# A change to a kernel

A Trainium2 kernel in Tile. Each change is traced through the code before it is run; then its result is given, and at the end why.

## The inputs

From the reference program:

~~~python
D_MODEL = 1024
BATCH = 1
SEQ = 256
DEPTH = 2
D_FF = 4 * D_MODEL
NORM_EPS = 1e-6
N_EVEN = (DEPTH + 1) // 2
N_ODD = DEPTH // 2
GDN_HEADS = 8
GDN_HEAD_DIM = 64
GDN_WIDTH = GDN_HEADS * GDN_HEAD_DIM
GDN_CONV = 4
GDN_CHUNK = 64
SC_WIDTH = D_MODEL - GDN_WIDTH
SC_CONV = 3
EVEN_IN = 4 * GDN_WIDTH + 2 * GDN_HEADS + 3 * SC_WIDTH
NSA_HEADS = 16
NSA_HEAD_DIM = D_MODEL // NSA_HEADS
NSA_KV_GROUPS = 4
NSA_HPG = NSA_HEADS // NSA_KV_GROUPS
NSA_KV_WIDTH = NSA_KV_GROUPS * NSA_HEAD_DIM
CMP_BLOCK = 32
CMP_STRIDE = 16
CMP_HIDDEN = 256
SEL_BLOCK = 64
N_SELECT = 16
WINDOW = 512
Q_BLOCK = 128
ODD_IN = NSA_HEADS * NSA_HEAD_DIM + 6 * NSA_KV_WIDTH + 3 * NSA_HEADS
ROPE_THETA = 500000.0
ROPE_DIM = NSA_HEAD_DIM // 4
kernel_name = 'hybrid_gdn_shortconv_nsa_trunk'
_drawn_inputs = setup_inputs
def setup_inputs(seed: int = 0) -> dict:
    key = jax.random.key(seed)
    ks = jax.random.split(key, 24)
    f32 = jnp.float32
    def nrm(k, shape, scale):
        return jax.random.normal(k, shape, f32) * scale
    def gain(k, shape):
        return 1.0 + 0.01 * jax.random.normal(k, shape, f32)
    dt = jnp.exp(jax.random.uniform(ks[9], (N_EVEN, GDN_HEADS), f32, math.log(1e-3), math.log(0.1)))
    return {
        'x': nrm(ks[0], (BATCH, SEQ, D_MODEL), 1.0),
        'mix_norm': gain(ks[1], (DEPTH, D_MODEL)),
        'mlp_norm': gain(ks[2], (DEPTH, D_MODEL)),
        'w_up': nrm(ks[3], (DEPTH, D_MODEL, D_FF), D_MODEL ** -0.5),
        'w_down': nrm(ks[4], (DEPTH, D_FF, D_MODEL), D_FF ** -0.5),
        'final_norm': gain(ks[5], (D_MODEL,)),
        'ev_w_in': nrm(ks[6], (N_EVEN, D_MODEL, EVEN_IN), D_MODEL ** -0.5),
        'ev_qkv_conv': nrm(ks[7], (N_EVEN, GDN_CONV, 3 * GDN_WIDTH), GDN_CONV ** -0.5),
        'ev_a_log': jnp.log(jax.random.uniform(ks[8], (N_EVEN, GDN_HEADS), f32, 1.0, 16.0)),
        'ev_dt_bias': dt + jnp.log(-jnp.expm1(-dt)),
        'ev_o_norm': gain(ks[10], (N_EVEN, GDN_HEAD_DIM)),
        'ev_sc_conv': nrm(ks[11], (N_EVEN, SC_CONV, SC_WIDTH), SC_CONV ** -0.5),
        'ev_w_out': nrm(ks[12], (N_EVEN, GDN_WIDTH + SC_WIDTH, D_MODEL), D_MODEL ** -0.5),
        'od_w_in': nrm(ks[13], (N_ODD, D_MODEL, ODD_IN), D_MODEL ** -0.5),
        'od_cmp_pos': nrm(ks[14], (N_ODD, CMP_BLOCK, NSA_HEAD_DIM), 0.1),
        'od_cmp_k_w1': nrm(ks[15], (N_ODD, CMP_BLOCK * NSA_HEAD_DIM, CMP_HIDDEN), (CMP_BLOCK * NSA_HEAD_DIM) ** -0.5),
        'od_cmp_k_w2': nrm(ks[16], (N_ODD, CMP_HIDDEN, NSA_HEAD_DIM), CMP_HIDDEN ** -0.5),
        'od_cmp_v_w1': nrm(ks[17], (N_ODD, CMP_BLOCK * NSA_HEAD_DIM, CMP_HIDDEN), (CMP_BLOCK * NSA_HEAD_DIM) ** -0.5),
        'od_cmp_v_w2': nrm(ks[18], (N_ODD, CMP_HIDDEN, NSA_HEAD_DIM), CMP_HIDDEN ** -0.5),
        'od_w_out': nrm(ks[19], (N_ODD, NSA_HEADS * NSA_HEAD_DIM, D_MODEL), D_MODEL ** -0.5),
    }
def setup_inputs(seed=0):
    import zlib
    import numpy as np
    out = dict(_drawn_inputs(seed))
    spreads = {}
    factors = {'mix_norm': 11.58,
     'mlp_norm': 155.218,
     'final_norm': 157.98,
     'ev_o_norm': 200.0,
     'od_cmp_pos': 200.0,
     'od_cmp_k_w1': 23.24,
     'od_cmp_k_w2': 23.472,
     'od_w_in': 7.627,
     'od_cmp_v_w1': 8.0,
     'od_cmp_v_w2': 8.0,
     'od_w_out': 7.572}
    for name, (base, spread) in spreads.items():
        noise = np.random.default_rng([zlib.crc32(name.encode()), seed]).standard_normal(out[name].shape)
        drawn = base * np.exp(spread * noise) if base else spread * noise
        out[name] = jnp.asarray(drawn.astype(out[name].dtype))
    for name, factor in factors.items():
        out[name] = (out[name] * factor).astype(out[name].dtype)
    return out
~~~

## The kernel

This version passes the check below. Parts that the changes do not touch are left out, as marked.

~~~python
from contextlib import ExitStack
import numpy as np
import concourse.bass as bass
import concourse.bacc as bacc
import concourse.tile as tile
from concourse import mybir
from concourse.bass_utils import run_bass_kernel_spmd
F32 = mybir.dt.float32
F32R = mybir.dt.float32r
BF16 = mybir.dt.bfloat16
I32 = mybir.dt.int32
AF = mybir.ActivationFunctionType
OP = mybir.AluOpType
AX = mybir.AxisListType
PSUM = bass.MemoryType.PSUM
D = 1024
T = 256
KT = D // 128
# ... lines 19 to 21 left out
CH = 4096
UN = 1024
# ... lines 24 to 26 left out
STORE, GST = (0, 2, 4, 6, 8), (2,)
# ... lines 28 to 34 left out
TICK, BUSY = 10240 / 3, 1500.0
MAIN, SPLIT, SHARE, LIMIT, FLOOR, CAP, SPARE = 9, 0.5, 0.5, 300, -1500.0, 4000.0, 1
ORDER1 = ('kk', 'q0', 'kc', 'vg', 'cmp', 'q1', 'wo')
def _fm(w, ko):
    a = w.reshape(KT, 128, 4, 128)
    a = a.transpose(1, 0, 2, 3) if ko else a.transpose(1, 2, 0, 3)
    return a.reshape(128, CH)
def _plan():
    w = UN, (1,) * 4
    l1 = []
    for k in ORDER1:
        l1 += {'vg': [(560, (1,) * 8)], 'cmp': [(0, (UN,) * 8)], 'wo': [w, w]}.get(k, [w])
    return [(UN // 2, FIRST), (528, (1,) * 8)] + [w] * 7 + [w] * 16 + l1 + [w] * 16
def _layout(i):
    ev = i['ev_w_in'][0]
    od = i['od_w_in'][0]
    chunks = []
    seg = lambda w, a, b: w[:, a:b]
    tok = lambda w: w.reshape(KT, 128, -1).transpose(1, 0, 2).reshape(128, -1)
    first = [_fm(seg(ev, 512, 1024), not TOK_FIRST)]
    first.append(tok(np.concatenate([seg(ev, 1536, 1792), seg(ev, 2048, 2056),
                                      seg(ev, 1792, 2048), seg(ev, 2056, 2064)], axis=1)))
    chunks.extend(first[::-1] if TOK_FIRST else first)
# ... lines 58 to 65 stand in the diff
            chunks.append(_fm(up[:, c * 512:(c + 1) * 512], c == 0))
        d4 = dn.reshape(32, 128, 8, 128).transpose(2, 1, 0, 3)
        for m in range(8):
            chunks.append(d4[m].reshape(128, CH))
    mlp(0)
    part = {'kc': [_fm(seg(od, 1024, 1536), ORDER1[0] == 'kc')]}
    ks, vs, kw, vw = [od[:, a:a + 256] for a in (1536, 1792, 2048, 2304)]
    kk = np.stack([ks.reshape(D, 2, 128), kw.reshape(D, 2, 128)], axis=2)
    part['kk'] = [_fm(kk.reshape(D, 512), ORDER1[0] == 'kk')]
    gl = od[:, 2560:].reshape(D, 4, 4, 3).transpose(0, 3, 2, 1).reshape(D, 48)
    vg = np.concatenate([vs, gl[:, :24], vw, gl[:, 24:]], axis=1)
    part['vg'] = [tok(vg)]
    part['cmp'] = [np.stack([i[n][0].reshape(16, 128, 256) for n in ('od_cmp_k_w1', 'od_cmp_v_w1')], axis=2)
                   .transpose(1, 0, 2, 3).reshape(128, 2 * CH)]
    q = od[:, :1024].reshape(D, 2, 2, 4, 64).transpose(0, 3, 1, 2, 4).reshape(D, 1024)
# ... lines 81 to 87 stand in the diff
    par = {}
    col = lambda v: v.reshape(-1, 128).T
    rep = lambda v: np.broadcast_to(v.reshape(1, -1), (128, v.size))
    par['wn'] = np.concatenate([col(v) for v in (i['mix_norm'][0], i['mlp_norm'][0], i['mix_norm'][1],
                                                 i['mlp_norm'][1], i['final_norm'])], axis=1)
    par['ident'] = np.eye(128)
    par['hsel'] = np.kron(np.eye(2), np.ones((64, 1)))
    par['taps'] = i['ev_qkv_conv'][0].reshape(4, 12, 128).transpose(2, 1, 0).reshape(128, 48)
# ... lines 96 to 101 left out
    par['lvl'] = np.concatenate([((b[:, None] // s) % 2 == 1) & (c[None, :] // s == b[:, None] // s - 1)
                                 for s in (1, 2, 4, 8, 16)], axis=1)
    par['i32'] = b[:, None] == c[None, :]
    par['onorm'] = rep(i['ev_o_norm'][0])
    par['sctap'] = i['ev_sc_conv'][0].reshape(3, 4, 128).transpose(2, 1, 0).reshape(128, 12)
# ... lines 107 to 109 left out
    one, zero = np.ones((48, T)), np.zeros((48, T))
    par['rc'] = np.tile(np.concatenate([cs, cs, one]), (2, 1))
# ... lines 112 to 116 left out
    par['pos'] = i['od_cmp_pos'][0].reshape(16, 2, 64).transpose(1, 2, 0).reshape(128, 16)
    for nm, k in (('w2k', 'od_cmp_k_w2'), ('w2v', 'od_cmp_v_w2')):
        par[nm] = i[k][0].reshape(2, 128, 64).transpose(1, 0, 2).reshape(128, 128)
# ... lines 120 to 122 left out
    for k, v in par.items():
# ... lines 124 to 126 left out
        parts.append(v)
    xt = i['x'][0].reshape(T, KT, 128).transpose(2, 1, 0).reshape(128, KT * T)
    c32 = lambda a: np.ascontiguousarray(a, dtype=np.float32)
    flat = []
    for c, (n, split) in zip(chunks, _plan(), strict=True):
        for per in split:
            k = per * n or per
            flat.append(np.ravel(c[:, :k]))
            c = c[:, k:]
    return c32(np.concatenate(flat)), c32(xt), c32(np.concatenate(parts, axis=1)), off
class Order:
    OUT = {None: 0.0, 'PE': 175.0, 'V': 10.0, 'A': 10.0, 'G': 10.0, 'D': 1200.0}
    IN = {'PE': 43.0, 'V': 23.0, 'A': 23.0, 'G': 68.0, 'D': 60.0}
    OVER = {'PE': 0.0, 'V': 80.0, 'A': 95.0, 'G': 40.0, 'D': 0.0}
    def __init__(self, banks):
        self.free = {k: 1500.0 for k in self.IN}
# ... lines 143 to 149 stand in the diff
        c = self.cur
        if prio is None:
            prio = 1 if c is None or c.prio in (MAIN, SPLIT) else c.prio
        s = Stream(gen, prio, c)
        self.streams.append(s)
        self._next(s, None)
    def flag(self, name):
        self.flags.setdefault(name, self._now())
    def _now(self):
        c = self.cur
        return max(c.hold, c.t + self.OUT[c.last])
    def release(self, bank):
        self.banks.append((self._now(), self.held.pop(id(bank))[0]))
    def give(self, name):
        self.tokens[name].append(self._now())
    def _lag(self, s, eng):
        return 0.0 if eng == s.last else self.OUT[s.last] + self.IN[eng]
    def spend(self, eng, cost, cols=0.0, port=False):
        c = self.cur
        start = max(self.free[eng], c.hold + self.IN[eng], c.t + self._lag(c, eng))
        if eng == 'PE':
            tick = int(start / TICK)
            if self.cols.get(tick - 1, 0.0) < BUSY:
                cost *= 2
            self.cols[tick] = self.cols.get(tick, 0.0) + cols
            gap = min(start - self.free[eng], 3000.0)
            self.debt = min(max(FLOOR, self.debt + SHARE * 2.4 * (cost + gap) - cols), CAP)
        elif eng == 'G':
            start = max(start, self.port[2])
            self.port[:2] = start, start + cost
        elif port:
            if self.port[0] - cost < start < self.port[1]:
                start = self.port[1]
            self.port[2] = start + cost
# ... lines 184 to 189 stand in the diff
    def _next(self, s, value):
        prev, self.cur = self.cur, s
        try:
            s.want = s.gen.send(value)
        except StopIteration:
            self.streams.remove(s)
        self.cur = prev
    def _start(self, s):
        w = s.want
        if isinstance(w, str):
            return max(self.free[w], s.hold + self.IN[w], s.t + self._lag(s, w)), w
        if isinstance(w, dict):
            now = lambda e: max(self.free[e], s.hold + self.IN[e], s.t + self._lag(s, e))
            e = min(w, key=lambda e: now(e) + w[e])
            return now(e), e
        if w[0] == 'flag':
            at = self.flags.get(w[1])
        elif w[0] == 'bank':
            k = self.spare if s.prio == MAIN else 0
            at = sorted(self.banks)[k][0] if len(self.banks) > k else None
        else:
            at = min(self.tokens.setdefault(w[1], [0.0] * w[2]), default=None)
        return None if at is None else max(s.t, s.hold, at), at
    def run(self):
        while self.streams:
            best = None
            for i, s in enumerate(self.streams):
                t, at = self._start(s)
                prio = -1 if s.prio == MAIN and self.debt > self.limit else s.prio
                if t is not None:
                    key = t + (0.0 if isinstance(s.want, tuple) else YIELD[min(int(prio), 2)]), prio, i
                    if best is None or key < best[0]:
                        best = key, s, at
            assert best, [s.want for s in self.streams]
            _, s, at = best
            w, value = s.want, None
            if isinstance(w, (str, dict)):
                value = at
            else:
                s.hold = max(s.hold, at)
                if w[0] == 'bank':
                    slot = min(self.banks)
# ... lines 232 to 237 stand in the diff
class Stream:
    def __init__(self, gen, prio, parent):
        self.gen, self.prio, self.want = gen, prio, None
        self.t, self.last, self.hold = (parent.t, parent.last, parent.hold) if parent else (0.0, None, 0.0)
TABLES = {AF.Exp: ('e',), AF.Ln: ('l',), AF.Silu: ('s',), AF.Tanh: ('e', 's')}
class Timed:
    def __init__(self, order, name, eng):
        self.order, self.name, self.eng = order, name, eng
    def __getattr__(self, op):
        f = getattr(self.eng, op)
        def call(*a, **k):
            r = f(*a, **k)
            self.order.spend(self.name, *self.cost(op, a, k))
# ... lines 251 to 266 left out
    def other(self, op, a, k, aps, size):
# ... lines 268 to 288 left out
        need = TABLES.get(a[2] if op == 'activation' else None)
        swap = 0.0
        if need and self.order.table not in need:
            self.order.table, swap = need[0], 1283.0
        return (swap + (150 if aps[1].space == PSUM else 188) + 0.85 * n + 95 * isinstance(k.get('scale'), bass.AP)
                + 190 * ('accum_out' in k)),
# ... lines 295 to 301 stand in the diff
    with ExitStack() as ctx, tc.manual_schedule():
        _build(ctx, nc, tc, wts, xin, parin, out, off)
def view(bank, *shape):
    v = bank[:, :int(np.prod(shape))]
    names = "abcd"[:len(shape)]
    return v.rearrange("p (%s) -> p %s" % (" ".join(names), " ".join(names)), **dict(zip(names, shape)))
def _build(ctx, nc, tc, wts, xin, parin, out, off):
    e = Ctx()
    order = e.order = Order(8)
    V, A, PE, G = e.eng = [Timed(order, n, x) for n, x in (('V', nc.vector), ('A', nc.scalar), ('PE', nc.tensor),
                                                           ('G', nc.gpsimd))]
    e.nc, e.tc, e.off = nc, tc, off
    spawn, flag, release = order.spawn, order.flag, order.release
    pool = lambda name, bufs=1, **k: ctx.enter_context(tc.tile_pool(name=name, bufs=bufs, **k))
    const = pool("const")
    stage = pool("stage", SB)
    unitp = pool("unit")
    actp = pool("act", 1)
    tmp = e.tmp = pool("tmp", 2)
    psum = pool("ps", space=PSUM)
    order.get_bank = lambda i: psum.tile([128, 512], F32, name=f"b{i}")
    npar = off['rc'][0]
    par = const.tile([128, npar], F32, name="par")
# ... lines 325 to 335 stand in the diff
        b = yield BANK
        for _ in range(WARM):
            yield 'PE'
            PE.matmul(b, w[:, :128], w, start=True, stop=True)
        release(b)
    pieces, units, left, raw, place = [], [], [], [], []
    at = slot = 0
    for n, split in _plan():
        fits = 2 if 0 < n * max(split) <= UN // 2 else 1
        for j in range(len(split)):
            place.append((slot + j // fits, j % fits * (UN // 2)))
        slot = place[-1][0] + 1
        left += [0] * (slot - len(left))
        for per in split:
            if n:
                units += [(len(pieces), u * n, n) for u in range(per)]
            else:
                raw.append(len(pieces))
            left[place[len(pieces)][0]] += per
            pieces.append((at, per * n or per))
            at += 128 * pieces[-1][1]
    staged, made, taken = {}, {}, [0]
    def get(dst, src, k, name):
        yield 'D'
        nc.sync.dma_start(dst, src)
        order.spend('D', k * 512 / 330)
        flag(name)
# ... lines 363 to 366 left out
    def loads():
        cut = off['ident'][0]
        before = {P2: [get(par[:, cut:], parin[:, cut:npar], npar - cut, 'par2')],
                  RT: [get(e.rtab, parin[:, npar:].rearrange("p (a t) -> p a t", a=2), 2 * T, 'rtab')]}
# ... lines 371 to 373 left out
        before[HEAD] = head + before.get(HEAD, [])
        for p, (pos, k) in enumerate(pieces):
            for g in before.get(p, ()):
                yield from g
            slot, o = place[p]
# ... lines 379 to 385 left out
    def splits(first):
        for i in range(first, len(units), 2):
# ... lines 388 to 393 left out
            hi = unitp.tile([128, UN + 64], F32R, name=f"uh{i % UB}", tag=f"uh{i % UB}")[:, 32:32 + UN]
            lo = unitp.tile([128, UN + 64], F32R, name=f"ul{i % UB}")[:, :UN]
# ... lines 396 to 408 left out
        G.dma_start(lo.bitcast(F32), src, accum_op=OP.add)
        order.later(DLAT)
        split_done(i)
    def split_done(i):
        slot = place[units[i][0]][0]
# ... lines 414 to 417 left out
    def unit(keep=1):
        n = taken[0]
        taken[0] += 1
        if n >= keep:
            flag(f'ud{n - keep}')
        yield 'flag', f'u{n}'
        return made[n]
# ... lines 425 to 429 left out
    e.unit, e.unit_done = unit, lambda back: flag(f'ud{taken[0] - back}')
    P = e.P = lambda k: par[:, off[k][0]:off[k][0] + off[k][1]]
# ... lines 432 to 453 left out
    def mm256(acc, hi, lo, xh, xl, first, last):
        PE.matmul(acc, hi, xh, start=first, stop=False)
        PE.matmul(acc, hi, xl, start=False, stop=False)
        PE.matmul(acc, lo, xh, start=False, stop=last)
    e.mm512, e.mm256 = mm512, mm256
    def banks(n):
        r = []
        for _ in range(n):
            b = yield BANK
            r.append(b)
        return r
    e.banks = banks
    def proj_ko(norm, evac, wide=True, prio=None, per=2):
        accs = yield from banks(4)
        def piece(k, m, u):
            at = k % per * 512 + m * 128
            s = slice(at, at + 128)
            hi, lo = u
            if wide:
                mm512(accs[m], hi[:, s], lo[:, s], norm.x[:, k], k == 0, k == KT - 1)
            else:
                mm256(accs[m][:, :T], hi[:, s], lo[:, s], norm.x[:, k, 0], norm.x[:, k, 1], k == 0, k == KT - 1)
# ... lines 476 to 495 left out
    def proj_m(x, n, evac, wide=False):
        for m in range(n):
            hi, lo = yield from unit()
# ... lines 499 to 508 left out
    def proj_tok(norm, half, finish, prio=None):
        accs = yield from banks(4)
        for k in range(KT):
            hi, lo = yield from unit()
# ... lines 513 to 521 left out
    def proj_out(x, ready, nxt):
        accs = yield from banks(4)
        for k in range(KT - 2):
            yield from ready(k)
            hi, lo = yield from unit()
            for m in range(8):
                if m % GO == 0:
                    yield 'PE'
                s = slice(m * 128, m * 128 + 128)
                mm256(view(accs[m // 2], 2, T)[:, m % 2], hi[:, s], lo[:, s], *x(k), k == 0 and m % 2 == 0, False)
        us = []
        for k in (KT - 2, KT - 1):
            yield from ready(k)
            u = yield from unit(1 + len(us))
            us.append(u)
        def evac(m, acc):
            yield 'V'
            V.tensor_add(X[:, m - 1:m + 1], X[:, m - 1:m + 1], view(acc, 2, T))
            release(acc)
            spawn(nxt.ready(m - 1))
            spawn(nxt.ready(m))
        for m in range(8):
            for k in (KT - 2, KT - 1):
                yield 'PE'
                hi, lo = us[k - KT + 2]
                s = slice(m * 128, m * 128 + 128)
                mm256(view(accs[m // 2], 2, T)[:, m % 2], hi[:, s], lo[:, s], *x(k), False, k == KT - 1 and m % 2 == 1)
# ... lines 549 to 554 stand in the diff
        tb = tmp.tile([128, T], F32, name="tb", bufs=3)
        A.activation(tb, acc[:, T:], AF.Copy)
        yield 'V'
        V.tensor_add(dst, acc[:, :T], tb)
        release(acc)
    def hilo(hi, lo, src):
        yield 'A'
        A.activation(hi, src, AF.Copy)
        yield 'V'
        V.tensor_sub(lo, src, hi.bitcast(F32))
    def rsqrt(dst, v, n):
        t = tmp.tile([128, 16], F32, name="rqt", bufs=3)[:, :n]
        V.tensor_scalar(dst.bitcast(I32), v.bitcast(I32), -0.5, float(0x5f3759df), op0=OP.mult, op1=OP.add)
        V.tensor_mul(t, dst, dst)
        V.tensor_mul(t, t, v)
        V.scalar_tensor_tensor(t, t, -10 / 3, t, op0=OP.add, op1=OP.mult)
        V.scalar_tensor_tensor(dst, t, 5.0, dst, op0=OP.add, op1=OP.mult)
        V.tensor_mul(t, dst, dst)
        V.scalar_tensor_tensor(t, t, -27 / 1024, v, op0=OP.mult, op1=OP.mult)
        V.scalar_tensor_tensor(dst, t, 9 / 16, dst, op0=OP.add, op1=OP.mult)
    e.addab, e.hilo, e.rsqrt = addab, hilo, rsqrt
    class Norm:
        def __init__(self, idx, last=False):
            self.idx, self.last = idx, last
# ... lines 579 to 581 left out
        def ready(self, m):
            w = self.w[:, m:m + 1]
            if self.acc is None:
                self.acc = tmp.tile([128, T], F32, name="nacc", bufs=1)
                if not self.last:
                    x = actp.tile([128, KT * 2 * T + 64], F32R, name="x")[:, 16:16 + KT * 2 * T]
                    self.x = x.rearrange("p (k a t) -> p k a t", k=KT, a=2)
            if not self.last:
                pick = yield dict(A=400, V=261 + (XBIAS if self.idx else XB0))
                if pick == 'A':
                    A.activation(self.x[:, m, 0], X[:, m], AF.Copy, scale=w)
                else:
                    V.tensor_scalar(self.x[:, m, 0], X[:, m], w, None, op0=OP.mult)
                yield 'V'
                V.scalar_tensor_tensor(self.x[:, m, 1], X[:, m], w, self.x[:, m, 0].bitcast(F32),
                                       op0=OP.mult, op1=OP.subtract)
                flag(f'n{self.idx}x{m}')
            self.begun += 1
            first = self.begun == 1
            if not first:
                yield 'take', 'sq', 3
            yield 'A'
            self.count += 1
            last = self.count == KT
            sq = self.acc if first else tmp.tile([128, T], F32, name="sq", bufs=3)
            A.activation(sq, X[:, m], AF.Square)
            if first:
                flag(f'n{self.idx}first')
            else:
                yield 'flag', f'n{self.idx}first'
                if last:
                    yield 'flag', f'n{self.idx}sum'
                    spawn(self.finish(sq), 0)
                else:
                    pick = yield dict(V=334) if not self.idx else dict(G=687)
                    (V if pick == 'V' else G).tensor_add(self.acc, self.acc, sq)
                    order.give('sq')
                    self.sums += 1
                    if self.sums == KT - 2:
                        flag(f'n{self.idx}sum')
            if self.last:
                yield 'G'
                G.tensor_mul(X[:, m], X[:, m], w.to_broadcast([128, T]))
                flag(f'xw{m}')
        def finish(self, sq):
            if not self.last:
                yield 'V'
                V.tensor_add(self.acc, self.acc, sq)
                order.give('sq')
            parts = [self.acc, sq] if self.last else [self.acc]
# ... lines 632 to 637 stand in the diff
                              stop=(t == 1 and x is parts[-1]))
            yield 'V'
            ms = tmp.tile([128, 2], F32, name="ms")
            V.tensor_scalar(ms, ss[:, :2], 1.0 / D, EPS, op0=OP.mult, op1=OP.add)
            release(ss)
            self.col = const.tile([128, 2], F32, name="ncol", bufs=2)
            rsqrt(self.col, ms, 2)
# ... lines 645 to 650 stand in the diff
                self.rows = rb[:, :T]
                flag('rows')
            yield 'A'
            self.rbc = const.tile([128, T], F32, name="rbc", bufs=2)
            A.activation(self.rbc, rb[:, :T], AF.Copy)
            if not self.last:
                release(rb)
            flag(f'norm{self.idx}')
    def main():
        n0 = Norm(0)
        def start(m):
            yield 'flag', f'x{m}'
            yield 'flag', 'par'
            yield from n0.ready(m)
        for m in range(KT):
# ... lines 666 to 670 left out
        order.limit, order.spare = 1e9, SPARE1
# ... lines 672 to 674 left out
        n4 = Norm(4, last=True)
        yield from mlp(e, n3, n4)
        def store(i, a, b):
            for m in range(a, b):
                yield 'flag', f'xw{m}'
            eng = 'G' if i in GST else 'V'
# ... lines 681 to 683 left out
            (G if eng == 'G' else V).tensor_mul(X[:, a:b], X[:, a:b], rows[:, None, :].to_broadcast([128, b - a, T]))
# ... lines 685 to 693 left out
def mlp(e, n, nxt):
    tc, tmp, X, order = e.tc, e.tmp, e.X, e.order
    V, A, PE, G = e.eng
    with tc.tile_pool(name="up", bufs=1) as up:
        U = up.tile([128, 32, 2, T], F32R, name="U")
        def evac(base):
            def f(m, acc):
                yield 'take', 'mlp', 3
                yield 'A'
                t = tmp.tile([128, T], F32, name="t", bufs=3)
                A.activation(t, acc[:, :T], AF.Relu)
                order.release(acc)
                u = up.tile([128, T], F32, name="u", bufs=3)
                A.activation(u, t, AF.Square)
                A.activation(U[:, base + m, 0], u, AF.Copy)
                yield 'V'
                V.tensor_sub(U[:, base + m, 1], u, U[:, base + m, 0].bitcast(F32))
                order.flag(f'U{n.idx}.{base + m}')
                order.give('mlp')
            return f
        yield from e.proj_ko(n, evac(0), wide=False)
# ... lines 715 to 732 left out
        for m in range(KT):
            acc = yield BANK
            for k in range(32):
                if k % 8 == 0:
                    hi, lo = yield from e.unit()
# ... lines 738 to 743 left out
def layer0(e, n, nxt):
    nc, tc, tmp, X, P, ident, order = e.nc, e.tc, e.tmp, e.X, e.P, e.ident, e.order
    V, A, PE, G = e.eng
    rsqrt, hilo, banks = e.rsqrt, e.hilo, e.banks
    spawn, flag, release, give = order.spawn, order.flag, order.release, order.give
    with ExitStack() as ctx:
        p1 = ctx.enter_context(tc.tile_pool(name="g1", bufs=1))
        p2 = ctx.enter_context(tc.tile_pool(name="g2", bufs=2))
        m4 = ctx.enter_context(tc.tile_pool(name="m4", bufs=1))
# ... lines 753 to 873 left out
        def conv_evac(m0, dst, done, pool=(), twice=False):
            left = [4]
            def evac(m, acc):
                yield 'flag', 'norm0'
                kind = 'pool' if m in pool else 'conv'
                yield 'take', kind, 2
                yield 'V'
                pre = padded(kind)
                V.tensor_mul(pre[:, 4:], acc[:, :T], n.rbc)
                release(acc)
                yield 'take', 'cv' + kind, CVB[kind]
                c = p2.tile([128, T], F32, name="cv" + kind, bufs=CVB[kind])
                w = taps[:, m0 + m]
                if m in pool:
                    yield from pool_conv(c, pre, w, 4)
                else:
                    pick = yield TAP
                    if pick == 'A':
                        A.activation(c, pre[:, 4:], AF.Copy, scale=w[:, 3:4])
                    else:
                        V.tensor_scalar(c, pre[:, 4:], w[:, 3:4], None, op0=OP.mult)
                    for j in range(3):
                        yield 'V'
                        V.scalar_tensor_tensor(c, pre[:, 1 + j:1 + j + T], w[:, j:j + 1], c, op0=OP.mult, op1=OP.add)
                give(kind)
                if twice:
                    yield 'A'
                    A.activation(dst[:, m], c, AF.Tanh, scale=0.5)
                    yield 'V'
                    V.scalar_tensor_tensor(dst[:, m], dst[:, m], 1.0, c, op0=OP.add, op1=OP.mult)
                else:
                    yield 'flag', 'E1'
                    if GZ:
                        yield 'flag', 'eg'
                    yield 'A'
                    A.activation(dst[:, m], c, AF.Silu)
                give('cv' + kind)
                left[0] -= 1
                if not left[0]:
                    flag(done)
# ... lines 914 to 969 left out
        def invert(c):
# ... lines 971 to 984 left out
            def step(shift, mask=None):
                yb = yield BANK
# ... lines 987 to 1047 left out
        def solve(c, rhs):
            x = big(f"x{c}")
            lb, hb = yield from banks(2)
            lo, hi = view(lb, 8, 64), view(hb, 8, 64)
# ... lines 1052 to 1058 left out
            yb = yield BANK
# ... lines 1060 to 1129 left out
        ya = []
        def output(c):
# ... lines 1132 to 1161 left out
            ss = tmp.tile([128, 8], F32, name="oss")
# ... lines 1163 to 1172 left out
            if c == 0:
                p1.tile([128, 40], F32, name="gap1")
                ya.extend(p1.tile([128, 4, T], F32R, name=f"ya{a}", tag=("kb", "yl")[a]) for a in range(2))
# ... lines 1176 to 1180 left out
        yb = []
        sc = {}
        def cg_evac(m, acc):
            if m == 0:
# ... lines 1185 to 1187 left out
                sc['cg'] = p1.tile([128, 4, T], F32, name="CG", tag="vf")
                sc['r2'] = tmp.tile([128, T], F32, name="r2", bufs=1)
# ... lines 1190 to 1209 left out
        def bg_evac(m, acc):
# ... lines 1211 to 1213 left out
            if not yb:
                yb.extend(m4.tile([128, 4, T], F32R, name=f"yb{a}") for a in range(2))
            yield 'V'
            t = p2.tile([128, T], F32, name="bgt", tag="lsq")
            V.tensor_mul(t, acc[:, :T], sc['cg'][:, m])
            release(acc)
            yield from hilo(yb[0][:, m], yb[1][:, m], t)
            give('bg')
            flag(f'yb{m}')
# ... lines 1223 to 1237 left out
        yield from e.proj_m(n.x, 4, bg_evac)
        def ready(k):
            if k < 4:
                yield 'flag', f'yb{k}'
# ... lines 1242 to 1248 stand in the diff
    hilo, banks = e.hilo, e.banks
    spawn, flag, release, give = order.spawn, order.flag, order.release, order.give
    with ExitStack() as ctx:
        p1 = ctx.enter_context(tc.tile_pool(name="a1", bufs=1))
        p2 = ctx.enter_context(tc.tile_pool(name="a2", bufs=2))
        small = lambda nm, *sh: p1.tile([128, *sh], F32, name=nm)
        KC = p1.tile([128, 2, 4, 128], F32, name="kc", tag="px1_4")
        rtab, rope = e.rtab, small("rope", 2, T)
        rs8, hcol = small("rs8", 2), small("hcol", 2)
        swap = [(i + 8) % 16 if i < 16 else i for i in range(32)]
        KD = p1.tile([128, 2, 2, 2, T], F32R, name="KD")
        KL = p1.tile([128, 2, 2, T], F32R, name="KL")
        VT, gate = small("VT", 2, 2, 256), small("gate", 2, 48)
        gates = gate.rearrange("p t (b i g) -> p t b i g", b=3, i=4)
        KCB = small("KCB", 2, 2, 16)
        VCB = [small(f"VCB{p}", 128) for p in range(2)]
        VCB2 = [[p1.tile([128, 128], F32R, name=f"vcb{p}{a}") for a in range(2)] if CL else VCB[p] for p in range(2)]
        hv = small("hv", 2, 4, 32)
        ohl = [None] * 4
        pcs = [small(f"pc{b}", 2, 4, 32) for b in range(2)]
        cneg = P('cneg').rearrange("p (t n) -> p t n", t=2)
        valid = P('valid').rearrange("p (t n) -> p t n", t=2)
        def clear():
            yield 'G'
            for t in (*VCB, *pcs, KCB, hv):
                G.memset(t, 0.0)
            flag('cleared')
        def scales():
            yield 'flag', 'norm2'
            yield 'V'
            for t, f in ((rs8, 0.125), (hcol, 0.5)):
                V.tensor_scalar(t, n.col, f, None, op0=OP.mult)
            flag('scales')
            yield 'G'
# ... lines 1283 to 1285 left out
            V.tensor_scalar(rtab, rope, 0.125, None, op0=OP.mult)
            flag('ropeq')
        def copy(dst, src, eng):
            n = int(np.prod(src.shape[1:]))
            ps = src.space == PSUM
            pick = yield dict(A=(52 if ps else 95) + 0.83 * n, V=68 + (1.04 if ps else 0.52) * n) if PK else eng
# ... lines 1292 to 1308 left out
        p1.tile([128, 16], F32, name="gap1")
# ... lines 1310 to 1321 left out
        def ks_evac(m, acc):
# ... lines 1323 to 1336 left out
            own = [slice(64 * s, 64 * s + 64) for s in range(2)]
            for s in range(2):
                yield from copy(KD[own[s], s, m // 2, m % 2], t[own[s]], 'A')
            for s in range(2):
                yield from copy(KD[own[1 - s], s, m // 2, m % 2], t[own[s]], 'V')
            yield 'V'
            for s in range(2):
                V.tensor_sub(KL[own[s], m // 2, m % 2], t[own[s]], KD[own[s], s, m // 2, m % 2].bitcast(F32))
            give('ks')
            flag(f'ks{m}')
        def v_evac(accs):
            yield 'flag', 'scales'
            for t in range(2):
                for b in range(2):
                    yield 'A'
                    a = accs[2 * t + b]
# ... lines 1353 to 1356 left out
            V.tensor_scalar(gate, gate, 0.5, 0.5, op0=OP.mult, op1=OP.add)
            flag('VT')
        def compress():
            for i in range(2):
                yield 'flag', f'blocks{i}'
            hb = yield BANK
# ... lines 1363 to 1373 left out
        def compressed(hb):
# ... lines 1375 to 1381 left out
            tb = yield BANK
# ... lines 1383 to 1421 left out
        def attend(i, p, QQ, use):
            u = 2 * i + p
            yield 'take', f'slot{u % SLOTS}', 1
# ... lines 1425 to 1431 left out
            (V if pick == 'V' else G).tensor_mul(r, QQ[:, p], rtab[:, 0])
# ... lines 1433 to 1437 left out
            yield 'take', 'qr', 3
            qr = p2.tile([128, 2, T], F32R, name="qr", bufs=3)
            own = [slice(64 * s, 64 * s + 64) for s in range(2)]
            for s in range(2):
                yield from copy(qr[own[s], s], r[own[s]], 'A')
            yield 'V'
            for s in range(2):
                V.tensor_sub(qr[own[1 - s], s], r[own[s]], qr[own[s], s].bitcast(F32))
            give('rope')
            nm, den = (p2.tile([128, 2, 2, 2], F32, name=k, bufs=SLOTS) for k in ("nm", "den"))
            PX = [p1.tile([128, 2, 2, 128 * (t + 1)], F32, name=f"px{t}_{u % SLOTS}") for t in range(2)]
            for b in range(2):
# ... lines 1450 to 1469 stand in the diff
        def soften(u, s, t, bank, sc, PX, nm, den):
            yield 'V'
            V.tensor_reduce(nm[:, t, s], sc, axis=AX.X, op=OP.max, negate=True)
            for b in range(2):
                yield 'A'
                A.activation(PX[t][:, s, b], sc[:, b], AF.Exp, bias=nm[:, t, s, b:b + 1],
# ... lines 1476 to 1481 stand in the diff
                for s in range(2):
                    yield 'flag', f'px{u}.{s}{t}'
            yield 'flag', 'VT'
            yield 'V'
            V.reciprocal(den, den)
            V.tensor_mul(den, den, gates[:, :, 1:3, i, 2 * p:2 * p + 2].rearrange("p t b g -> p t g b"))
            for b in range(2):
                for s in range(2):
                    for t in range(2):
                        x, w, n = PX[t][:, s, b], den[:, t, s, b:b + 1], 128 * (t + 1)
                        pick = yield dict(V=128 + 0.52 * n, A=145 + 0.83 * n, G=160 + 2.09 * n) if PW else 'V' if t else 'G'
                        if pick == 'V':
                            V.tensor_scalar(x, x, w, None, op0=OP.mult)
# ... lines 1495 to 1500 left out
        def compare(i, QQ, use):
            yield 'flag', 'cmp0'
            yield 'take', 'compare', 2
            cb = yield BANK
            cs = view(cb, 2, 2, 32)
# ... lines 1506 to 1534 left out
            pb = yield BANK
            pt = view(pb, 2, 128)
# ... lines 1537 to 1550 left out
        def combine(i, p, PX):
            u = 2 * i + p
            yield 'flag', f'pw{u}.0'
            ob = yield BANK
            O = ob[:, :T]
            turns, spreads = [4], [2]
            for b in range(2):
                yield 'flag', f'pw{u}.{b}'
                tss = [None, None]
                for s in range(2):
                    spawn(turn(u, b, s, PX, tss, turns))
                spawn(spread(i, p, b, tss, O, spreads))
            yield 'flag', f'pv{u}'
            yield 'flag', 'cmp1'
            yield 'flag', f'pct{i}'
            yield 'PE'
            pct, left = pcts[i]
            if CL:
                x = pct.rearrange("p a t q -> p a (t q)")
                e.mm256(O, *VCB2[p], x[:, 0], x[:, 1], False, True)
# ... lines 1571 to 1575 left out
            if ohl[i] is None:
                ohl[i] = p1.tile([128, 2, 2, T], F32R, name=f"ohl{i}", tag=f"ohl{i}")
            yield from hilo(ohl[i][:, 0, p], ohl[i][:, 1, p], O)
            release(ob)
            flag(f'o{u}')
        def turn(u, b, s, PX, tss, left):
            tb = yield BANK
# ... lines 1583 to 1588 stand in the diff
            left[0] -= 1
            if not left[0]:
                give(f'slot{u % SLOTS}')
            ts = p2.tile([128, 384], F32, name="pts", tag="pts", bufs=PTS)
            yield from copy(ts, tp, 'V' if s else 'A')
            release(tb)
            tss[s] = ts
            flag(f'ts{u}.{b}{s}')
        def spread(i, p, b, tss, O, left):
# ... lines 1598 to 1600 left out
            for s in range(2):
                g = 2 * p + s
                PE.matmul(O[64 * s:64 * s + 64], VT[:, 0, b, g * 64:g * 64 + 64], tss[s][:, :256],
                          start=left[0] == 2, stop=False)
            for s in range(2):
                g = 2 * p + s
                PE.matmul(O[64 * s:64 * s + 64, 128:], VT[:, 1, b, g * 64:g * 64 + 64], tss[s][:, 256:],
# ... lines 1608 to 1612 left out
        cur = {}
        def q_evac(base):
            def f(m, acc):
                i, p = divmod(base + m, 2)
                if p == 0:
                    yield 'take', 'QQ', 3
                    cur[i] = p2.tile([128, 2, T], F32, name="QQ", bufs=3), [3], [2]
# ... lines 1620 to 1635 left out
        for k in ORDER1:
            if k in ('kc', 'kk'):
                evac, wide = (kc_evac, False) if k == 'kc' else (ks_evac, False)
                if k == ORDER1[0]:
                    yield from e.proj_ko(n, evac, wide=wide)
                else:
                    yield from e.proj_m(n.x, 4, evac, wide=wide)
            elif k == 'vg':
                yield from e.proj_tok(n, 280, v_evac)
            elif k == 'cmp':
                yield from compress()
            elif k in ('q0', 'q1'):
# ... lines 1648 to 1654 stand in the diff
    nc = bacc.Bacc("TRN2", target_bir_lowering=False, num_devices=1)
    arrays, aps = {}, []
    for name, a in (("wts", wts), ("xt", xt), ("par", par)):
        arrays[name] = a
        aps.append(nc.dram_tensor(name, a.shape, mybir.dt.from_np(a.dtype), kind="ExternalInput").ap())
    out = nc.dram_tensor("out_0_dram", (128, KT, T), F32, kind="ExternalOutput").ap()
# ... lines 1661 to 1664 left out
    return np.ascontiguousarray(o.transpose(2, 1, 0).reshape(1, T, D))
~~~

## The check

Each version is built for the chip and then run in the instruction-level simulator with its race detector on. The run must end, and the outputs must be finite and agree with the reference within bounds. A version can fail by a data race, a semaphore race, a deadlock, NaN or inf, wrong values, a read of memory that it has not written, or a refusal by the build. The simulator fills memory that was never written with NaN and refuses most reads of bytes that still belong to an earlier tile. Tile gives a tile its slot at its first write; tiles of one tag take their slots in the order in which the code first writes them, while other ready work may be reordered; a deadlock over slots is found when the kernel is built. The race detector takes semaphore waits and drains, with what follows from them, as order. Queue order serves between TensorE's matmuls and transposes, except in the row-tile case below; on another engine it does not order a compute instruction's write after an earlier compute instruction's read, whatever the distance. It also counts as data races, when nothing orders them, two engines on one PSUM bank and 32-partition quadrant, reads included; two matmuls from different row tiles of one tiling mode into one bank and quadrant; and two Pool instructions in which different Q7 cores both read or both write the same 16 partitions, the cores being counted from each operand's start partition. A wait on an engine's compute instruction covers its earlier compute instructions. Most reads of SBUF or PSUM bytes last written under another tensor's name are refused, padding included.

## Change 1, to the kernel above

~~~diff
--- before.py
+++ after.py
@@ -58,8 +58,11 @@
     for c in (1024, 0, 2576, 3088, 2064):
         chunks.append(_fm(seg(ev, c, c + 512), False))
     eo = i['ev_w_out'][0].reshape(2, 4, 128, 1024)
-    for h in (1, 0):
-        chunks.append(eo[h].transpose(1, 0, 2).reshape(128, CH))
+    if HALF[0]:
+        a = eo[::-1].reshape(8, 128, 2, 512).transpose(2, 1, 0, 3)
+        chunks.extend(a.reshape(2, 128, CH))
+    else:
+        chunks.extend(eo[h].transpose(1, 0, 2).reshape(128, CH) for h in (1, 0))
     def mlp(l):
         up, dn = i['w_up'][l], i['w_down'][l]
         for c in range(8):
@@ -81,7 +84,8 @@
     for c in range(2):
         part[f'q{c}'] = [_fm(q[:, c * 512:(c + 1) * 512], False)]
     wo = i['od_w_out'][0].reshape(2, 2, 4, 64, 1024).transpose(2, 0, 1, 3, 4).reshape(1024, 1024)
-    part['wo'] = [h.transpose(1, 0, 2).reshape(128, CH) for h in wo.reshape(2, 4, 128, 1024)]
+    part['wo'] = [h.transpose(1, 0, 2).reshape(128, CH) for h in
+                  (wo.reshape(8, 128, 2, 512).transpose(2, 0, 1, 3) if HALF[1] else wo.reshape(2, 4, 128, 1024))]
     for k in ORDER1:
         chunks.extend(part[k])
     mlp(1)
@@ -143,7 +147,7 @@
         self.port = [0.0, 0.0, 0.0]
         self.streams, self.cur, self.flags = [], None, {}
         self.banks = [(0.0, i) for i in range(banks)]
-        self.get_bank, self.held, self.spare = None, {}, SPARE
+        self.get_bank, self.held, self.since, self.spare = None, {}, {}, SPARE
         self.tokens, self.table = {}, 'e'
         self.cols, self.debt, self.limit = {}, 0.0, LIMIT
     def spawn(self, gen, prio=None):
@@ -184,6 +188,10 @@
         c.t = start + cost
         self.free[eng] = c.t - self.OVER[eng]
         c.last = eng
+    def idle(self, eng, bank):
+        c = self.cur
+        start = max(c.hold + self.IN[eng], c.t + self._lag(c, eng))
+        return start - max(self.free[eng], self.since[id(bank)] + self.IN[eng])
     def later(self, ns):
         self.cur.t += ns
         self.cur.last = None
@@ -232,6 +240,7 @@
                     self.banks.remove(slot)
                     value = self.get_bank(slot[1])
                     self.held[id(value)] = slot[1], value
+                    self.since[id(value)] = slot[0]
                 elif w[0] == 'take':
                     self.tokens[w[1]].remove(min(self.tokens[w[1]]))
             self._next(s, value)
@@ -295,7 +304,8 @@
 BANK = ('bank',)
 UB, SB, SPARE1 = 4, 8, 0
 SLOTS, PTS = 4, 4
-WARM = 9
+WARM, KEEP, KMAX = 11, 900.0, 8
+ONE, WO, HALF = 1, 0, (0, 0)
 class Ctx:
     pass
 def build(nc, tc, wts, xin, parin, out, off):
@@ -325,11 +335,21 @@
     X = e.X = const.tile([128, KT, T], F32, name="X")
     e.rtab = const.tile([128, 2, T], F32, name="rtab")
     ones = const.tile([128, 1], F32, name="ones")
+    e.zeros = const.tile([128, 512], BF16, name="zeros")
+    def keep(bank):
+        gap = order.idle('PE', bank)
+        if gap > KEEP:
+            n = min(int((gap - 400) / 215), KMAX)
+            for _ in range(n):
+                nc.tensor.matmul(bank, e.zeros[:, :128], e.zeros, start=True, stop=True)
+            at = int(order.free['PE'] / TICK)
+            order.cols[at] = order.cols.get(at, 0.0) + n * 512
+    e.keep = keep
     def begin():
         yield 'V'
         V.memset(ones, 1.0)
         tmp.tile([128, 72], F32, name="gap", bufs=1)
-        w = unitp.tile([128, 2 * UN + 128], BF16, name="warm", tag=f"uh{UB - 1}")[:, :512]
+        w = e.zeros
         V.memset(w, 0.0)
         yield 'A'
         A.activation(tmp.tile([128, 1], F32, name="tb", bufs=3), ones, AF.Copy)
@@ -549,6 +569,37 @@
             if m % 2:
                 spawn(evac(m, accs[m // 2]))
         e.unit_done(2)
+    def proj_half(x, ready, nxt):
+        def evac(m, acc):
+            yield 'V'
+            V.tensor_add(X[:, m - 1:m + 1], X[:, m - 1:m + 1], view(acc, 2, T))
+            release(acc)
+            spawn(nxt.ready(m - 1))
+            spawn(nxt.ready(m))
+        for half in range(2):
+            accs = yield from banks(2)
+            def piece(k, m, u):
+                at = k % 2 * 512 + m * 128
+                hi, lo = (a[:, at:at + 128] for a in u)
+                mm256(view(accs[m // 2], 2, T)[:, m % 2], hi, lo, *x(k), k == 0 and m % 2 == 0, k == KT - 1 and m % 2 == 1)
+            for k in range(KT - 2):
+                yield from ready(k)
+                if k % 2 == 0:
+                    u = yield from unit()
+                for m in range(4):
+                    yield 'PE'
+                    piece(k, m, u)
+            for k in (KT - 2, KT - 1):
+                yield from ready(k)
+            u = yield from unit()
+            for m in range(4):
+                for k in (KT - 2, KT - 1):
+                    yield 'PE'
+                    piece(k, m, u)
+                if m % 2:
+                    spawn(evac(4 * half + m, accs[m // 2]))
+        e.unit_done(1)
+    e.proj_half = proj_half
     e.proj_ko, e.proj_m, e.proj_tok, e.proj_out = proj_ko, proj_m, proj_tok, proj_out
     def addab(acc, dst):
         yield 'A'
@@ -632,6 +683,8 @@
             yield 'flag', 'par2'
             ss = yield BANK
             yield 'PE'
+            if self.last:
+                keep(ss)
             for i, x in enumerate(parts):
                 for t in range(2):
                     PE.matmul(ss[:, t:t + 1], x[:, t * 128:t * 128 + 128], ones, start=(t == 0 and i == 0),
@@ -645,6 +698,8 @@
             flag(f'col{self.idx}')
             rb = yield BANK
             yield 'PE'
+            if self.last:
+                keep(rb)
             for t in range(2):
                 PE.transpose(rb[:, t * 128:t * 128 + 128], self.col[:, t:t + 1].to_broadcast([128, 128]), ident)
             if self.last:
@@ -1242,7 +1297,7 @@
             else:
                 yield 'flag', 'ya0'
                 yield 'flag', 'ya1'
-        yield from e.proj_out(lambda k: [y[:, k % 4] for y in (yb if k < 4 else ya)], ready, nxt)
+        yield from (e.proj_half if HALF[0] else e.proj_out)(lambda k: [y[:, k % 4] for y in (yb if k < 4 else ya)], ready, nxt)
 def layer1(e, n, nxt):
     nc, tc, tmp, X, P, ident, order = e.nc, e.tc, e.tmp, e.X, e.P, e.ident, e.order
     V, A, PE, G = e.eng
@@ -1450,20 +1505,29 @@
                 yield 'flag', f'ks{2 * p + b}'
             for t in range(2):
                 n = 128 * (t + 1)
-                bk = yield from banks(2)
-                sc = [view(b, 2, n) for b in bk]
+                one = ONE and not t
+                if one:
+                    b = yield BANK
+                    bk, sc = [b, b], [view(b, 2, 2, n)[:, s] for s in range(2)]
+                else:
+                    bk = yield from banks(2)
+                    sc = [view(b, 2, n) for b in bk]
                 q = slice(t * 128, t * 128 + 128)
                 yield 'PE'
+                e.keep(bk[0])
                 for s in range(2):
-                    PE.matmul(sc[s], qr[:, s, q], KD[:, s, p, :, :n], start=True, stop=False)
+                    PE.matmul(sc[s], qr[:, s, q], KD[:, s, p, :, :n], start=not (one and s), stop=False)
                 yield 'PE'
                 for s in range(2):
                     PE.matmul(sc[s], qr[own[s], s, q], KL[own[s], p, :, :n], start=False, stop=False)
                 yield 'PE'
                 for s in range(2):
                     PE.matmul(sc[s][:, :, n - 128:], e.identb, e.ngeb[:, None, :].to_broadcast([128, 2, 128]),
-                              start=False, stop=True)
-                    spawn(soften(u, s, t, bk[s], sc[s], PX, nm, den))
+                              start=False, stop=not one or s == 1)
+                    if not one:
+                        spawn(soften(u, s, t, bk[s], sc[s], PX, nm, den))
+                if one:
+                    spawn(soften2(u, bk[0], PX, nm, den))
             give('qr')
             spawn(weigh(i, p, PX, den))
             spawn(combine(i, p, PX))
@@ -1476,6 +1540,17 @@
                              accum_out=den[:, t, s, b:b + 1])
             release(bank)
             flag(f'px{u}.{s}{t}')
+        def soften2(u, bank, PX, nm, den):
+            sc = view(bank, 2, 2, 128)
+            yield 'V'
+            V.tensor_reduce(nm[:, 0], sc, axis=AX.X, op=OP.max, negate=True)
+            for s in range(2):
+                for b in range(2):
+                    yield 'A'
+                    A.activation(PX[0][:, s, b], sc[:, s, b], AF.Exp, bias=nm[:, 0, s, b:b + 1],
+                                 accum_out=den[:, 0, s, b:b + 1])
+                flag(f'px{u}.{s}0')
+            release(bank)
         def weigh(i, p, PX, den):
             u = 2 * i + p
             for t in range(2):
@@ -1583,6 +1658,7 @@
             tp = tb[:, :384]
             yield 'take', 'pts', PTS
             yield 'PE'
+            e.keep(tb)
             PE.transpose(tp[:, :128], PX[0][:, s, b], ident)
             PE.transpose(tp[:, 128:256], PX[1][:, s, b, :128], ident)
             PE.transpose(tp[:, 256:], PX[1][:, s, b, 128:], ident)
@@ -1648,7 +1724,8 @@
                 yield from e.proj_m(n.x, 4, q_evac(4 * int(k[1])))
         def ready(k):
             yield 'flag', f'o{k}'
-        yield from e.proj_out(lambda k: [ohl[k // 2][:, a, k % 2] for a in range(2)], ready, nxt)
+        yield 'flag', f'o{WO}'
+        yield from (e.proj_half if HALF[1] else e.proj_out)(lambda k: [ohl[k // 2][:, a, k % 2] for a in range(2)], ready, nxt)
 def kernel(**inputs):
     i = {k: np.asarray(v) for k, v in inputs.items()}
     wts, xt, par, off = _layout(i)
~~~

### Trace

1. Hunks in order.
- `_layout`: the even out-projection chunks and `part['wo']` get a `HALF` branch.
- `Order`: new dict `since`, new method `idle`, one line in `run`.
- Constants: `WARM` 9 to 11; new `KEEP`, `KMAX`, `ONE=1`, `WO=0`, `HALF=(0,0)`.
- `_build`: new const tile `e.zeros` [128,512] bf16 and new function `keep`; warm-up reads `e.zeros` in place of a tile under tag `uh3`.
- New `proj_half`.
- `Norm.finish`: `keep(ss)` and `keep(rb)` when `self.last`.
- `layer0` and `layer1`: choice between `proj_half` and `proj_out`; `layer1` gets a flag wait on `o0`.
- `attend`: at t=0 one PSUM bank in place of two, new start and stop flags, `soften2`.
- `turn`: `keep(tb)`.

2. Layout with `HALF=(0,0)`. `chunks.extend(eo[h]... for h in (1, 0))` appends the same two arrays in the same order. `wo.reshape(2, 4, 128, 1024)` gives h of shape (4,128,1024), and the transpose is the old one. `zip(..., strict=True)` still sees equal counts. The packed data does not change, and `proj_half` is defined but never run.

3. `since` and `idle`. Does every bank given to `keep` have an entry? `self.since[id(value)] = slot[0]` is set when `yield BANK` is served, before the stream resumes. `bk[0]`, `tb`, `ss` and `rb` all come from that path. `slot` is `min(self.banks)`, a pair (time, index), so `slot[0]` is a time. A reused id is overwritten at the next grant. `OUT` has a `None` key, so `_lag` is defined. Plain arithmetic.

4. `e.zeros`: who writes it before the first read? `w = e.zeros; V.memset(w, 0.0)` in `begin`, all 512 columns and 128 partitions, under that tile's own name. The warm matmuls read `w[:, :128]` and `w`. The `keep` calls sit in layer 1 and in the last norm, which need weights and the norm chain, and are issued far later. The stationary operand is 128x128 bf16, the moving one 128x512, the output 512 fp32 columns: one 2 KiB bank, which is legal. `uh3` loses its warm tile; its next tile is one of the unit tiles, which has the same size: (1024+64)*4 = 4352 bytes against (2048+128)*2 = 4352. Growth is 1 KiB per partition in const; the total cannot be formed from the printed lines.

5. `keep(bank)` before real groups. The dummies write zeros with start=True over a bank that the stream already holds. In `finish`, the first matmul on `ss` has `start=(t == 0 and i == 0)`, clearing the whole bank's bits; column 1 is then overwritten because its bit is clear. In `turn` the three fp32 transposes overwrite 0:384, as they did on a bank with stale contents. In `attend` the s=0 matmul has start=True. The dummies use all 128 rows and precede full-row instructions, so PE queue order serves. No zeros or stale sums leak.

6. `attend`, t=0: flags by hand. `one = ONE and not t` is True. n=128, so `view(b, 2, 2, n)[:, 0]` is columns 0:256 and `[:, 1]` columns 256:512 of one bank.
- First loop: s=0 has `start=not (True and 0)`, True; s=1 has `start=not (True and 1)`, False. The first clears the whole bank's bits and sets 0:256. The second finds 256:512 clear and overwrites. This is the "first_mm only on the first matmul there, disjoint columns" idiom that the Trainium skill's PSUM page allows.
- Third loop: columns `n-128:` are 0:128 of each b, both halves, start False, so both add. Stop comes at s=1 only, and `last_mm` does nothing on the chip.
The values therefore add up as intended if the instructions land one after another.

7. Does the second loop keep that assumption? The lines are `PE.matmul(sc[s], qr[own[s], s, q], KL[own[s], p, :, :n], start=False, stop=False)`, with `own = [slice(64 * s, 64 * s + 64) for s in range(2)]`.
- s=0: both operands on partitions 0:64, K=64, row tile at row 0. Stationary is 128 queries wide, so the output covers partitions 0:128, all four quadrants, bank b columns 0:256.
- s=1: both operands on partitions 64:128, K=64, row tile at row 64. Output again partitions 0:128, bank b columns 256:512.
Both have the same 64-row tiling mode. They stand next to each other with no `yield`, and nothing on another engine lies between them. Before the change `sc[0]` and `sc[1]` were views of `bk[0]` and `bk[1]`, two banks; at t=1 they still are. At t=0 `bk, sc = [b, b], ...` puts them in one.

8. Is there anything that orders the pair? Disjoint columns do not help: the Trainium skill's PSUM page says that different row tiles may not access one bank at the same time, and reports the collision error for two TensorE writes from different row tiles into one bank and quadrant. Tile gives two TensorE instructions queue order only, which the check does not accept across row tiles. The first loop's full-row matmuls come before both and the mask matmuls after both; neither separates them. The printed lines hold no semaphore or drain between them. The conflict occurs for every u from 0 to 7, at t=0, whatever order the streams take.

9. `soften2`. The reduce of `view(bank, 2, 2, 128)` along X gives [128,2,2], matching `nm[:, 0]` indexed (s,b). The activations read `sc[:, s, b]` with bias `nm[:, 0, s, b:b+1]` and accumulate to `den[:, 0, s, b:b+1]`, the layout that `weigh` uses. It flags `px{u}.00` and `px{u}.10`, the names that `weigh` waits for. `release(bank)` comes once, after the last read, for a bank taken once. V and A on this bank follow each other through `nm`, as the bias needs it. Sound.

10. `yield 'flag', f'o{WO}'` waits for `o0`, set by `combine` at u=0; it comes before `proj_out` takes four banks, so it only frees banks for longer. `proj_out` then waits for `o0` anyway in `ready(0)`. No cycle.

11. Weighing. The dummies, the zeros tile, the accumulation flags and the new softmax stream all close. The 1 KiB growth is a small unproved risk of refusal. The paired K=64 matmuls at t=0 write one bank and the same quadrants from row tiles 0 and 64, on every schedule, and the race detector counts that. The expected first failure is a data race in `attend`, reached at the first head pair of layer 1.

Verdict before the run: it fails with a data race (chance of passing: 4 in 100).

### Result

The version failed with a data race.

~~~text
PsumBankConflict: PSUM bank conflict (core 0): PE WRITE(b2_5513) and the earlier PE WRITE(b2_5513) both use PSUM bank 2, partitions 0-31, and nothing orders them: the earlier instruction is PE instruction #3531 and engine PE is only synchronized with PE instructions through #3504. PSUM collision: two Tensor Engine matmuls from different row tiles (stationary operands at SBUF partitions 0 and 64, tiling mode 64x128) write the same PSUM bank quadrant (partitions 0-127 and 0-127) without ordering. The PE array runs different row tiles of one tiling mode concurrently; on trn2 this is NRT error 1004 (PSUM_COLLISION) at 4 or more fp32 columns per matmul and silently wrong sums at 1-2 columns.
Prior Instruction I-5519 :  PE Matmult out=[dt.float32@b2_5513_set:[[512, 128], [1, 256]]] in=[dt.float32r@KL_4968_set:[[1024, 64], [256, 2], [1, 128]], dt.float32r@qr_5345_set:[[512, 64], [1, 128]]] start_tensor_calc=False stop_tensor_calc=False tile_size=(64, 128) tile_position=(0, 0) 
Current Instruction I-5520 :  PE Matmult out=[dt.float32@b2_5513_set+256:[[512, 128], [1, 256]]] in=[dt.float32r@KL_4968_set+65536:[[1024, 64], [256, 2], [1, 128]], dt.float32r@qr_5345_set+33024:[[512, 64], [1, 128]]] start_tensor_calc=False stop_tensor_calc=False tile_size=(64, 128) tile_position=(64, 0) 
~~~

## Trying a fix

Steps 7 and 8 of the trace found this fault: I-5519 and I-5520 are the `KL` matmuls for s=0 (row 0) and s=1 (row 64), columns 0 and 256 of `b2_5513`. The repair tried puts a semaphore chain between them while keeping one bank.

~~~diff
--- before.py
+++ after.py
@@ -1514,17 +1514,22 @@
                     sc = [view(b, 2, n) for b in bk]
                 q = slice(t * 128, t * 128 + 128)
-                yield 'PE'
-                e.keep(bk[0])
-                for s in range(2):
-                    PE.matmul(sc[s], qr[:, s, q], KD[:, s, p, :, :n], start=not (one and s), stop=False)
-                yield 'PE'
-                for s in range(2):
-                    PE.matmul(sc[s], qr[own[s], s, q], KL[own[s], p, :, :n], start=False, stop=False)
-                yield 'PE'
-                for s in range(2):
-                    PE.matmul(sc[s][:, :, n - 128:], e.identb, e.ngeb[:, None, :].to_broadcast([128, 2, 128]),
-                              start=False, stop=not one or s == 1)
-                    if not one:
-                        spawn(soften(u, s, t, bk[s], sc[s], PX, nm, den))
+                for part in ((0,), (1,)) if one else ((0, 1),):
+                    if part[0]:
+                        yield 'V'
+                        V.tensor_reduce(nm[:, 0, 0], sc[0], axis=AX.X, op=OP.max, negate=True)
+                    yield 'PE'
+                    if not part[0]:
+                        e.keep(bk[0])
+                    for s in part:
+                        PE.matmul(sc[s], qr[:, s, q], KD[:, s, p, :, :n], start=True, stop=False)
+                    yield 'PE'
+                    for s in part:
+                        PE.matmul(sc[s], qr[own[s], s, q], KL[own[s], p, :, :n], start=False, stop=False)
+                    yield 'PE'
+                    for s in part:
+                        PE.matmul(sc[s][:, :, n - 128:], e.identb, e.ngeb[:, None, :].to_broadcast([128, 2, 128]),
+                                  start=False, stop=True)
+                        if not one:
+                            spawn(soften(u, s, t, bk[s], sc[s], PX, nm, den))
                 if one:
                     spawn(soften2(u, bk[0], PX, nm, den))
@@ -1544,5 +1549,5 @@
             sc = view(bank, 2, 2, 128)
             yield 'V'
-            V.tensor_reduce(nm[:, 0], sc, axis=AX.X, op=OP.max, negate=True)
+            V.tensor_reduce(nm[:, 0, 1], sc[:, 1], axis=AX.X, op=OP.max, negate=True)
             for s in range(2):
                 for b in range(2):
~~~

The s=0 maximum waits for that head's finished group, and Tile's bank-level dependency makes the s=1 group wait for the maximum, so row tile 64 follows row tile 0 by semaphores. The second start clears only written bits; columns 0:256 keep their finished scores. No tile or bank is added. Remaining risks are `nm` getting its slot earlier and a changed stream order exposing a second fault; both look small. Chance of passing: 86 in 100.

The patched version passed the check.

The run confirms that the semaphore chain from the s=0 matmuls through the first maximum to the s=1 group removes the race, and no second fault showed. The patched version was not run on a chip. It cures the fault and keeps one bank at t=0. It gives up the single reduce instruction for both heads and the unbroken run of t=0 matmuls: the s=1 group now waits for the s=0 maximum. The t=1 pair keeps two banks and needs no mending.

## Why change 1 failed

The deciding rule stands in the message and in the Trainium skill's PSUM page: different row tiles of one tiling mode may not write one bank and quadrant unordered, and disjoint columns give no shelter. In the kernel before the change the same matmuls went to `bk[0]` and `bk[1]`, two banks. A chip would be harmed: at 256 columns the page gives error 1004 (this kernel not run on a chip).

The trace in hindsight. Steps 7 and 8 decided it. The failure arose in the simulator, so the build accepted the 1 KiB `zeros` tile; that settles the space doubt in steps 4 and 11. The patched version leaves `keep` and the `o0` wait as they were and passes, which agrees with steps 5 and 10 in the simulator; no printed line shows how many dummy matmuls `keep` issued. It gives each head its own start and stop at t=0, so its pass does not test the accumulation flags that step 6 follows. It keeps the activations, flags and single release of `soften2`, but splits the maximum, so step 9 is borne out for those parts. Step 4 leans on left-out lines for the space total, and says so.

To carry over. When two PSUM accumulators are merged into one bank, check each matmul of the group for its contraction partitions: K=64 operands at partitions 0 and 64 are different row tiles and, in one tiling mode, may not write that bank and quadrant unordered, even at disjoint columns.
